# A change to a kernel

A Trainium2 kernel in Tile. Each change is traced through the code before it is run; then its result is given, and at the end why.

## The inputs

From the reference program:

~~~python
D_MODEL = 1024
BATCH = 1
SEQ = 1024
DEPTH = 1
CHUNK = 64
Q_BLOCK = 128
PLE_DIM = 256
GDN_HEADS = 4
GDN_DK = 128
GDN_DV = 128
GDN_CONV = 4
MLA_HEADS = 4
MLA_NOPE = 128
MLA_ROPE = 64
MLA_V = 128
MLA_Q_LORA = 384
MLA_KV_LORA = 256
ROPE_THETA = 10000.0
D_FF = 2816
FFN_CONV = 3
ALPHA = (2.0 * DEPTH) ** 0.25
BETA = (8.0 * DEPTH) ** -0.25
NORM_EPS = 1e-6
GDN_QK = GDN_HEADS * GDN_DK
GDN_VW = GDN_HEADS * GDN_DV
D_IN = 2 * GDN_QK + 2 * GDN_VW + 2 * GDN_HEADS + MLA_Q_LORA + MLA_KV_LORA + MLA_ROPE
D_MIX = GDN_VW + MLA_HEADS * MLA_V
kernel_name = "hybrid_gdn_mla_convffn_deepnorm"
_drawn_inputs = setup_inputs
def setup_inputs(seed: int = 0) -> dict:
    key = jax.random.key(seed)
    ks = jax.random.split(key, 24)
    f32 = jnp.float32
    L = DEPTH
    def nrm(k, shape, scale):
        return jax.random.normal(k, shape, f32) * scale
    dt = jnp.exp(jax.random.uniform(ks[5], (L, GDN_HEADS), f32, math.log(1e-3), math.log(1e-1)))
    return {
        "x": nrm(ks[0], (BATCH, SEQ, D_MODEL), 1.0),
        "p": nrm(ks[1], (L, BATCH, SEQ, PLE_DIM), 1.0),
        "w_in": nrm(ks[2], (L, D_MODEL, D_IN), D_MODEL ** -0.5),
        "gdn_conv_w": nrm(ks[3], (L, GDN_CONV, 2 * GDN_QK + GDN_VW), GDN_CONV ** -0.5),
        "gdn_a_log": jnp.log(jax.random.uniform(ks[4], (L, GDN_HEADS), f32, 1.0, 16.0)),
        "gdn_dt_bias": dt + jnp.log(-jnp.expm1(-dt)),
        "gdn_norm_g": 1.0 + nrm(ks[6], (L, GDN_DV), 0.02),
        "mla_q_norm_g": 1.0 + nrm(ks[7], (L, MLA_Q_LORA), 0.02),
        "mla_w_q_up": nrm(ks[8], (L, MLA_Q_LORA, MLA_HEADS * (MLA_NOPE + MLA_ROPE)), MLA_Q_LORA ** -0.5),
        "mla_kv_norm_g": 1.0 + nrm(ks[9], (L, MLA_KV_LORA), 0.02),
        "mla_w_kv_up": nrm(ks[10], (L, MLA_KV_LORA, MLA_HEADS * (MLA_NOPE + MLA_V)), MLA_KV_LORA ** -0.5),
        "w_out": nrm(ks[11], (L, D_MIX, D_MODEL), BETA * D_MIX ** -0.5),
        "ln1_g": 1.0 + nrm(ks[12], (L, D_MODEL), 0.02),
        "ln1_b": nrm(ks[13], (L, D_MODEL), 0.02),
        "ffn_w_up": nrm(ks[14], (L, D_MODEL, 2 * D_FF), D_MODEL ** -0.5),
        "ffn_conv_w": nrm(ks[15], (L, FFN_CONV, 2 * D_FF), FFN_CONV ** -0.5),
        "ffn_conv_b": nrm(ks[16], (L, 2 * D_FF), 0.01),
        "ffn_w_down": nrm(ks[17], (L, D_FF, D_MODEL), BETA * D_FF ** -0.5),
        "ple_w_gate": nrm(ks[18], (L, D_MODEL, D_MODEL), D_MODEL ** -0.5),
        "ple_b_gate": nrm(ks[19], (L, D_MODEL), 0.01),
        "ple_w_proj": nrm(ks[20], (L, PLE_DIM, D_MODEL), BETA * PLE_DIM ** -0.5),
        "ln2_g": 1.0 + nrm(ks[21], (L, D_MODEL), 0.02),
        "ln2_b": nrm(ks[22], (L, D_MODEL), 0.02),
    }
def setup_inputs(seed=0):
    import zlib
    import numpy as np
    out = dict(_drawn_inputs(seed))
    spreads = {}
    factors = {'gdn_a_log': 2.87,
     'gdn_norm_g': 39.16,
     'mla_q_norm_g': 8.0,
     'mla_kv_norm_g': 8.0,
     'ln1_g': 2.844,
     'ln1_b': 2.722,
     'ffn_conv_b': 8.0,
     'ple_b_gate': 200.0,
     'ln2_g': 20.707,
     'ln2_b': 21.331}
    for name, (base, spread) in spreads.items():
        noise = np.random.default_rng([zlib.crc32(name.encode()), seed]).standard_normal(out[name].shape)
        drawn = base * np.exp(spread * noise) if base else spread * noise
        out[name] = __import__('jax').numpy.asarray(drawn.astype(out[name].dtype))
    for name, factor in factors.items():
        out[name] = (out[name] * factor).astype(out[name].dtype)
    return out
~~~

## The kernel

This version passes the check below. Parts that the changes do not touch are left out, as marked.

~~~python
import heapq
from contextlib import ExitStack
import numpy as np
import concourse.bass as bass
import concourse.tile as tile
from concourse import mybir
from concourse._compat import with_exitstack
F32 = mybir.dt.float32
F32R = mybir.dt.float32r
I32 = mybir.dt.int32
AF = mybir.ActivationFunctionType
ALU = mybir.AluOpType
AX = mybir.AxisListType
P = 128
SEQ = 1024
D = 1024
NH = 4
NTB = SEQ // P
NKT = D // P
# ... lines 20 to 22 left out
O_A = 2048
O_CQ = 2056
O_CKV = 2440
O_KR = 2696
# ... lines 27 to 66 left out
):
    nc = tc.nc
    xf, pf, of = x[0], p[0, 0], out[0]
    cpool = ctx.enter_context(tc.tile_pool(name="cpool", bufs=1))
    sb = ctx.enter_context(tc.tile_pool(name="sb", bufs=1))
    tiny = ctx.enter_context(tc.tile_pool(name="tiny", bufs=2))
    psum = ctx.enter_context(tc.tile_pool(name="psum", bufs=2, space=bass.MemoryType.PSUM))
    BUFS = {"s": 46, "gt": 17, "gp": 10, "raw": 3, "whi": 3, "wlo": 3}
    def sbuf(tag, shape, name, dt=F32):
        return sb.tile(shape, dt, tag=tag, bufs=BUFS[tag], name=name)
    def S(name, shape=None, dt=F32):
        return sbuf("s", shape or [P, 512], name, dt)
    def SR(name, shape=None):
        return S(name, shape, F32R)
    def H(name, shape=None, dt=F32):
        return sbuf("gt", shape or [P, 512], name, dt)
# ... lines 83 to 89 stand in the diff
    def wait(*aps):
        return max(0.0, max(ready.get(key(x[:] if not isinstance(x, bass.AP) else x), 0.0) for x in aps) - clock[0])
    def spawn(gen, delay=0.0):
        order[0] += 1
# ... lines 94 to 103 stand in the diff
        delay = next(gen, None)
        if delay is not None:
            spawn(gen, delay)
    def go():
        while events and events[0][0] <= clock[0]:
            hop()
    def until(cond):
        while not cond():
            hop()
    def settle(*aps):
        while events and wait(*aps) > 0.0 and events[0][0] < clock[0] + wait(*aps):
            hop()
    def finish():
        while events:
            hop()
    def book(engine, cost, delay, outs, ins):
        near = delay if engine == "pe" else 0.0
        at = max([clock[0], busy.get(engine, 0.0)]
                 + [ready.get(k, 0.0) - (near if writer.get(k) is engine else 0.0) for k in outs + ins])
        busy[engine] = at + cost
        for k in outs:
            ready[k], writer[k] = at + cost + delay, engine
        for k in outs + ins:
            used[k] = max(used.get(k, 0.0), at + cost + delay)
        return at + cost
    class Engine:
        def __init__(self, engine, fixed, rate, pinned=True):
            self.engine, self.fixed, self.rate, self.pinned = engine, fixed, rate, pinned
        def __getattr__(self, name):
            f = getattr(self.engine, name)
            def call(*a, **k):
                ins = f(*a, **k)
                if self.pinned and pins[0]:
                    tc.keep_in_program_order(ins)
                aps = [(n, x if isinstance(x, bass.AP) else x[:]) for n, x in list(enumerate(a)) + list(k.items())
                       if isinstance(x, bass.AP) or hasattr(x, "tensor")]
# ... lines 140 to 146 stand in the diff
                    for x in outs:
                        ready[x] = used[x]
                else:
                    book(self.engine, self.fixed + int(np.prod(shape[1:])) * self.rate, 0.12, outs, ins_)
            return call
# ... lines 152 to 155 left out
    def on_pe(ins, cost, o, *ops):
        clock[0] = book("pe", cost, 0.15, [key(o)], [key(x) for x in ops])
        if pins[1]:
            tc.keep_in_program_order(ins)
    def mm(o, a, b, start=True, stop=True, **k_):
        n = int(np.prod(b.shape[1:]))
        k = 1.0 if b.dtype == F32R else 4.0
        on_pe(nc.tensor.matmul(o, a, b, start=start, stop=stop, **k_), max((k - 1.0) * a.shape[-1] / 1900.0, n * k / 2370.0), o, a, b)
    def tr(o, a, i):
        on_pe(nc.tensor.transpose(o, a, i), 0.107, o, a)
    def bank(tag, shape, name):
        y = psum.tile(shape, F32, tag=tag, name=name)
        k = key(y[:])
        banks[tag].append(k)
        ready[k] = used.get(banks[tag].pop(0), 0.0)
        return y
    def room(*tags):
        return max(0.0, max(used.get(banks[t][0], 0.0) for t in tags) - clock[0])
    def A(name):
        return bank("A", [P, 1024], name)
    def B(name, shape=None):
        return bank("B", shape or [P, 512], name)
    def G(name, shape=None):
# ... lines 179 to 181 left out
    def f32(ap):
        return ap.bitcast(F32)
    def split(hi, lo, src, sub=None):
        act.copy(hi, src)
        (sub or dve).tensor_tensor(lo, src, f32(hi), op=ALU.subtract)
# ... lines 187 to 195 left out
    def split_w(src, shape, name, sub=None):
# ... lines 197 to 201 left out
    def prepare(w, src, shape, name, tags=("raw", "whi", "wlo")):
# ... lines 203 to 210 left out
    def mm3(outs, nk, w_hi, w_lo, r_hi, r_lo, order=((0,), (1,), (2,))):
# ... lines 212 to 222 left out
        for _ in range(3):
# ... lines 224 to 227 left out
    def inverse_root(y, h, e=None, between=()):
# ... lines 229 to 231 left out
        for _ in range(3):
# ... lines 233 to 239 left out
            else:
                dve.scalar_tensor_tensor(y, u, 1.5, y, op0=ALU.subtract, op1=ALU.mult)
# ... lines 242 to 244 left out
    def load_x(t):
        y = sbuf("gp", [P, 1024], f"xr{t}")
        sync.dma_start(out=y, in_=xf[t * P:(t + 1) * P])
        xr.append(y)
    xq = [[None] * 4, [None] * 4]
    def load_xq(i):
        for t in range(4):
            xq[i][t] = H(f"xq{i}{t}")
            sync.dma_start(out=xq[i][t], in_=xf[t * P:(t + 1) * P, i * 512:i * 512 + 512])
    load_xq(1)
    mats = S("mats", [P, 4, P])
# ... lines 256 to 264 left out
    nc.gpsimd.dma_start(out=gab[:, 0:4], in_=gdn_dt_bias.partition_broadcast(P).rearrange("p o h -> p (o h)"))
    nc.gpsimd.dma_start(out=gab[:, 4:8], in_=gdn_a_log.partition_broadcast(P).rearrange("p o h -> p (o h)"))
    junk = cpool.tile([P, P], F32, name="junk")
    w_in_v = w_in[0].rearrange("(k p) f -> p k f", p=P)
    cols_of = {"rab": [(O_KR, 64), (O_A, 8)]}
# ... lines 270 to 278 stand in the diff
    place = [-1]
    def prepare_job(j):
        name, cols = jobs[j]
        src, at = [], 0
        for c0, n in cols:
            src.append((lambda raw, at=at, n=n: raw[:, :, at:at + n], w_in_v[:, :, c0:c0 + n]))
            at += n
        yield from prepare(w_of[j], src, [P, NKT, at], name)
    def load_pair(f, half):
        raw = sbuf("raw", [P, 2, 4, P], f"win{f}_{half}")
        for n, name in enumerate(couples[f]):
            (c0, m), = cols_of[name]
            sync.dma_start(out=raw[:, n], in_=w_in_v[:, 4 * half:4 * half + 4, c0:c0 + m])
        pair_d[f][half] = raw
    def pair_operand(n):
        f, name = seq[n]
        d = pair_d[f]
        if name in ("P5", "P6") and "s" not in d:
            a11, a21, a12, a22 = d[0][:, 0], d[0][:, 1], d[1][:, 0], d[1][:, 1]
            d["s"] = H(f"win_s{f}", [P, 4, P])
            yield wait(d[1])
            pool.tensor_tensor(a21, a11, a21, op=ALU.subtract)
            pool.tensor_tensor(d["s"], a22, a21, op=ALU.subtract)
            pool.tensor_tensor(a11, d["s"], a11, op=ALU.add)
            pool.tensor_tensor(a12, a12, d["s"], op=ALU.subtract)
        half, i = {"P1": (0, 0), "P2": (1, 0), "P5": (0, 0), "P3": (1, 0), "P7": (0, 1), "P4": (1, 1), "P6": (None, None)}[name]
        src = d["s"] if half is None else d[half][:, i]
        w = sbuf(("whi", "wlo")[n % 2], [P, 2, 4, P], f"win{f}{name}", F32R)
        yield wait(d["s"] if half is None else d[half])
        act.copy(w[:, 0], src)
        yield wait(w)
        dve.tensor_tensor(w[:, 1], src, f32(w[:, 0]), op=ALU.subtract)
        d[name] = w
    def pair_operands():
        for n in range(len(seq)):
            while n > place[0] + 3:
                yield 0.3
            f, name = seq[n]
            for m in (n, n + 2):
                if m < len(seq) and seq[m][1] in ("P1", "P2") and int(seq[m][1] == "P2") not in pair_d[seq[m][0]]:
                    load_pair(seq[m][0], int(seq[m][1] == "P2"))
# ... lines 320 to 322 left out
    spawn(prepare_job(0))
    go()
    load_xq(0)
    spawn(prepare_job(1))
    go()
    for t in range(4, NTB):
        load_x(t)
    spawn(prepare_job(2))
    go()
    rows1 = S("rows1", [54, P])
    sync.dma_start(out=rows1[0:48], in_=gdn_conv_w[0].rearrange("t (f p) -> (t f) p", p=P))
    sync.dma_start(out=rows1[48:49], in_=gdn_norm_g)
    sync.dma_start(out=rows1[49:52], in_=mla_q_norm_g[0].rearrange("(f p) -> f p", p=P))
    sync.dma_start(out=rows1[52:54], in_=mla_kv_norm_g[0].rearrange("(f p) -> f p", p=P))
    xh = [[None, None] for _ in range(NKT)]
# ... lines 338 to 343 stand in the diff
        split(xh[k][hf], xl[k][hf], ps)
    def first_sums(i):
        for k in range(4 * i, 4 * i + 4):
            y = low["T4" if i else "T1", k % 4] = (H if i else S)(f"x{'T4' if i else 'T1'}{k % 4}")
            pool.tensor_tensor(y, f32(xh[k][0]), f32(xl[k][0]), op=ALU.add)
    def part_x(name, m):
        src = low.pop((name, m))
        hi = (HR if name == "T3" else SR)(f"x{name}h{m}")
        lo = (SR if name in ("T1", "T2") else HR)(f"x{name}l{m}")
        act.copy(hi, src)
        yield wait(hi)
        dve.tensor_tensor(lo, src, f32(hi), op=ALU.subtract)
        xb[name][m] = hi, lo
    ps0, ps1 = A("rab"), A("k0")
    pieces = {}
    nc.vector.memset(junk, 0.0)
    for _ in range(8):
        mm(ps1[:, 0:P], junk, junk)
    def transpose_xq(i):
        for k in range(4 * i, 4 * i + 4):
            pieces[k] = (B, G)[k % 2](f"xT0{k}")
# ... lines 365 to 375 left out
    for _ in range(WARM):
        tr(ps1[:, 384:512], xq[1][3][:, 0:P], ident)
    ks = (4, 5, 6, 7, 0, 1, 2, 3)
    for k in ks[0:4]:
        if k == 6:
            until(lambda: len(w_of[0]) == 2)
        split_x(0, k, pieces[k])
    spawn(lower_half())
    def second_half():
        yield wait(*xr)
        for k in range(NKT):
            m = k % 4
            ps = (B, G)[k % 2](f"xT1{k}")
# ... lines 389 to 394 stand in the diff
            if k < 4:
                sums = [("T1", "T3", "T1")]
            else:
                sums = [("T3", "T2", "T3"), ("T2", "T2", "T1"), ("T4", "T4", "T2")]
            for o, a, b in sums:
                pool.tensor_tensor(low[o, m], low[a, m], low[b, m], op=ALU.subtract)
            yield max(0.5, room("BG"[1 - k % 2]))
        for n, k, hf in (("B11", 0, 0), ("B21", 4, 0), ("B22", 4, 1)):
            xb[n] = [(xh[k + m][hf], xl[k + m][hf]) for m in range(4)]
# ... lines 404 to 410 left out
    spawn(second_half())
    spawn(matrices(), 2.0)
    vec1 = cpool.tile([P, 54], F32, name="vec1")
    def vectors():
        yield max(wait(rows1), room("B"))
        pv = B("pv1", [P, 54])
        tr(pv, rows1, ident[0:54, 0:54])
        dve.tensor_copy(vec1, pv)
    spawn(vectors(), 8.0)
    def x_part(x, k, hf):
        until(lambda: x[k][hf] is not None)
        return x[k][hf]
    def run_half(j, ps, hf):
        until(lambda: len(w_of[j]) == 2 and xh[-1][hf] is not None)
        hi, lo = w_of[j]
        m = hi.shape[2]
        mm3([ps[0:m, hf * 512:hf * 512 + 512]], NKT, lambda k: hi[:, ks[k]], lambda k: lo[:, ks[k]],
            lambda k, i: x_part(xh, ks[k], hf), lambda k, i: x_part(xl, ks[k], hf), ((0, 2, 1),) if j == 0 else ((0,), (1,), (2,)))
    def pair_product(n):
        f, name = seq[n]
# ... lines 431 to 438 stand in the diff
        bank_, block = TERMS[name]
        w, ps = d.pop(name), d[bank_]
        first = name in ("P1", "P2", "P5")
        for k in range(4):
            until(lambda: xb[block][k] is not None)
            h, l = xb[block][k]
            for i, (a, b) in enumerate(((0, h), (1, h), (0, l))):
                settle(w, b)
                mm(ps, w[:, a, k], b, start=first and k == i == 0, stop=k == 3 and i == 2, skip_group_check=not first)
                go()
    takers = {}
    def pair_after(n):
        f, name = seq[n]
        d, (a, b) = pair_d[f], couples[f]
        if name == "P1":
            if f == len(couples) - 1:
                d["C1"] = [S(f"c11_{f}"), S(f"c12_{f}")]
            else:
                y = sbuf("gp", [P, 2, 512], f"c1_{f}")
                d["C1"] = [y[:, 0], y[:, 1]]
            act.copy(d["C1"][0], d["X"])
        elif name == "P2":
            dve.tensor_add(d["C1"][0], d["Y"], d["C1"][0])
            takers[a[:-1]](a, "a", 0, d["C1"])
        elif name == "P5":
            d["C22"] = H(f"c22_{f}")
            act.copy(d["C22"], d["Y"])
        elif name == "P6":
            act.copy(d["C1"][1], d["X"])
        elif name == "P3":
            dve.tensor_add(d["C1"][1], d["Y"], d["C1"][1])
            takers[a[:-1]](a, "a", 1, d["C1"])
        elif name == "P7":
            dve.tensor_add(d["C22"], d["X"], d["C22"])
            takers[b[:-1]](b, "b", 1, [None, d["C22"]])
        else:
            takers[b[:-1]](b, "b", 0, [d["X"], d["C22"]])
    gs = cpool.tile([P, 11, NTB, NH], F32, name="gs")
    beta, nbe, egc, erev, etot, rq, g_t, tmp32, kss, br, bk = (gs[:, i] for i in range(11))
    g_hi = cpool.tile([P, NTB, NH], F32R, name="g_hi")
    g_lo = cpool.tile([P, NTB, NH], F32R, name="g_lo")
    krr = S("krr")
    abT = [None, None]
    done = set()
    def post_rab(hf, c):
        abT[hf] = H(f"abT{hf}", [8, 512])
        act.copy(abT[hf], c[64:72])
        act.copy(krr[64 * hf:64 * hf + 64], c[0:64])
        if hf == 1:
            spawn(gates())
    def gates():
        yield max(wait(*abT), room("B"))
# ... lines 491 to 493 left out
        xa, ua, za, z2, bexp = kss, br, bk, erev, etot
# ... lines 495 to 497 left out
        dve.tensor_tensor(xa, abp[:, :, 0:4], gab[:, None, 0:4].broadcast_to([P, NTB, NH]), op=ALU.add)
# ... lines 499 to 503 left out
        dve.tensor_mul(z2, za, za)
        dve.tensor_scalar(tmp32, z2, 2.0 / 15.0, 2.0 / 13.0, op0=ALU.mult, op1=ALU.add)
        for c in (11.0, 9.0, 7.0, 5.0, 3.0, 1.0):
            dve.tensor_mul(tmp32, tmp32, z2)
# ... lines 508 to 510 left out
        dve.scalar_tensor_tensor(g_t, tmp32, -1.0, ea[:, None, :].broadcast_to([P, NTB, NH]), op0=ALU.mult, op1=ALU.mult)
        dve.tensor_copy(g_hi, g_t)
        dve.tensor_sub(g_lo, g_t, f32(g_hi))
        yield max(wait(g_t), room("B"))
        cum = B("cum", [P, 3, NTB * NH])
        g_flat = g_t.rearrange("p t h -> p (t h)")
        mm(cum[:, 0], utri, g_flat, start=True, stop=True)
        mm(cum[:, 1], trist, g_flat, start=True, stop=True)
        mm(cum[:, 2], ones, g_flat, start=True, stop=True)
        act.activation(gs[:, 2:5].rearrange("p a t h -> p a (t h)"), cum, AF.Exp)
        dve.scalar_tensor_tensor(nbe, beta, -1.0, egc, op0=ALU.mult, op1=ALU.mult)
        done.add("gates")
    kd_d = tc.dram_tile([NTB, P, 512], F32, name="kd_d")
    ee_d = tc.dram_tile([NTB, P, 2, 512], F32, name="ee_d")
    qv_d = tc.dram_tile([4, NH, P, SEQ], F32, name="qv_d")
# ... lines 526 to 531 stand in the diff
        return col.unsqueeze(2).broadcast_to([P, NH, P])
    def sumsq(dst, ps):
        for h in range(NH):
            act.activation(junk, ps[:, h * P:(h + 1) * P], AF.Square, accum_out=dst[:, h:h + 1])
    hs = [slice(h * P, (h + 1) * P) for h in range(NH)]
    blk = [(t // 4, slice((t % 4) * P, (t % 4 + 1) * P)) for t in range(NTB)]
    def taps_of(f):
        return [vec1[:, (3 - i) * 12 + f:(3 - i) * 12 + f + 1] for i in range(4)]
# ... lines 540 to 542 left out
    def conv(f, y, src):
        act.activation(y, src, AF.Identity, scale=taps_of(f)[0])
# ... lines 545 to 548 left out
    def silu(y, src):
        while "decay" not in done:
# ... lines 551 to 553 left out
    live = set()
    def conv_taker(f_of, out_of, then):
        ys = {}
        def take(name, role, hf, c):
            f = f_of(name)
            def halves():
                if name not in ys:
                    while name[0] != "k" and len(live) > 1:
                        yield 0.3
                    if name not in ys:
                        if name[0] != "k":
                            live.add(name)
                        ys[name] = out_of(name)
                y = ys[name]
# ... lines 568 to 573 stand in the diff
                for i in {("a", 0): (0,), ("a", 1): (1,), ("b", 1): (), ("b", 0): (0, 1)}[role, hf]:
                    yield from silu(y[i], y[i])
                    then(name, i, y[i])
                    if (role, i) in (("a", 1), ("b", 1)):
                        live.discard(name)
            spawn(halves())
        return take
    kt = []
    for h in range(NH):
        pair = sbuf("gp", [P, 2, 512], f"kt{h}")
        kt.append([pair[:, 0], pair[:, 1]])
    flat = lambda v: v.rearrange("p t h -> p (t h)")
    def keep_key(name, hf, y):
        sync.dma_start(out=qv_d[3, int(name[1]), :, hf * 512:hf * 512 + 512], in_=y)
        done.add(f"{name}{hf}")
    take_k = conv_taker(lambda name: 4 + int(name[1]), lambda name: kt[int(name[1])], keep_key)
    lms = {}
    ees = {}
    def decay(t):
        whole = sbuf("gp", [P, 2, 512], f"gg{t}", F32R)
        gg = whole[:, 0], whole[:, 1]
        for y, g_, e in zip(gg, (g_hi, g_lo), (pool, dve)):
            e.tensor_tensor(heads(y), trist.unsqueeze(1).broadcast_to([P, NH, P]), bc(f32(g_[:, t])), op=ALU.mult)
        tag = "BG"[t % 2]
        yield max(wait(whole, maskr), room(tag))
        tp = (B, G)[t % 2](f"tp{t}")
        mm(tp, identr, maskr.unsqueeze(1).broadcast_to([P, NH, P]), stop=False)
        for i, y in enumerate(gg):
            mm(tp, utrir, y, start=False, stop=i == 1)
        ees[t] = sbuf("gp", [P, 2, 512], f"ee{t}")
        act.activation(ees[t][:, 0], tp, AF.Exp)
        yield max(wait(ees[t]), room("GB"[t % 2]))
        ep = (G, B)[t % 2](f"etp{t}")
        for h in range(NH):
            tr(ep[:, hs[h]], ees[t][:, 0, hs[h]], ident)
        act.copy(ees[t][:, 1], ep)
        yield wait(ees[t])
        sync.dma_start(out=ee_d[t], in_=ees[t])
        done.add(f"decay{t}")
    def decays():
        while "gates" not in done:
            yield 0.5
        for t in range(NTB):
            spawn(decay(t))
            while f"decay{t - 1}" not in done and t > 0:
                yield 0.2
        while f"decay{NTB - 1}" not in done:
# ... lines 621 to 628 stand in the diff
            yield room("GB"[t % 2])
            ps = (G, B)[t % 2](f"kt_ps{t}")
            for h in range(NH):
                tr(ps[:, hs[h]], kt[h][hf][:, c], ident)
# ... lines 633 to 657 stand in the diff
        lb = sbuf("gp", [P, 32, 32], "lb")
        lv = l_d.rearrange("t h (i r c) -> i (t h) r c", i=4, c=P)
        for i in range(4):
            sync.dma_start(out=lb[32 * i:32 * i + 32], in_=lv[i, :, :, 32 * i:32 * i + 32])
        tb_ = sbuf("gp", [P, 32, 32], "tb_")
# ... lines 663 to 665 left out
        for j in range(31):
            n, m = 31 - j, j + 1
            tv = H(f"sv_tmp{j}")[:, 0:n * m].rearrange("p (a b) -> p a b", b=m)
            pool.tensor_tensor(tv, lb[:, m:, j:j + 1].broadcast_to([P, n, m]),
                                    tb_[:, j:j + 1, 0:m].broadcast_to([P, n, m]), op=ALU.mult)
            pool.tensor_tensor(tb_[:, m:, 0:m], tb_[:, m:, 0:m], tv, op=ALU.subtract)
# ... lines 672 to 677 left out
        done.add("solved")
    def inverses():
        while "solved" not in done:
            yield 0.5
        for j in range(NTB // 2):
            pair = l_pairs[j] = sbuf("gp", [P, 2, 512], f"l{j}")
            for i in range(2):
                lms[2 * j + i] = pair[:, i]
                sync.dma_start(out=heads(pair[:, i]), in_=l_d[2 * j + i].rearrange("h (p c) -> p h c", c=P))
            aux = sbuf("whi", [P, 32, 32], f"solved{j}"), sbuf("wlo", [64, 2, 2, NH, 64], f"turned{j}")
            for i, d in enumerate((tb_d, ub_d)):
                v = d.rearrange("(b i) (r s) -> (i r) b s", i=4, s=32)
                sync.dma_start(out=aux[0][:, 8 * i:8 * i + 8], in_=v[:, 8 * j:8 * j + 8])
            yield wait(pair, aux[0]) + 3.0
            yield from inverse(j, *aux)
    l_pairs = {}
    def inverse(j, aux, aux2):
# ... lines 695 to 706 left out
        act.copy(ti[0:32, :, :, 0:32], tw[0:32])
        act.copy(ti[32:64, :, :, 32:64], tw[32:64])
        for i in range(2, 4):
            act.copy(u[32 * i:32 * i + 32, :, :, 32 * i:32 * i + 32], uw[32 * i:32 * i + 32])
        yield max(wait(nw, ti), room("G"))
        pu = G(f"inv_u{j}", [P, 2, NH, 64])
        for t, h in th:
            mm(pu[0:32, t, h, 0:32], tw[0:32, t, h], nw[0:32, t, h])
            mm(pu[32:64, t, h, 32:64], nw[0:32, t, h], tw[0:32, t, h])
            mm(pu[64:96, t, h, 0:32], tw[64:96, t, h], nw[64:96, t, h])
# ... lines 717 to 720 left out
        yield max(wait(u), room("B"))
        pw2 = B(f"inv_w2{j}", [64, 2, NH, 64])
        for t, h in th:
            mm(pw2[:, t, h], u[64:128, t, h, 0:64], u[64:128, t, h, 64:128])
        act.mul(nw2, pw2, -1.0)
        act.copy(u[0:32, :, :, 0:32], uw[0:32])
        act.copy(u[32:64, :, :, 32:64], uw[32:64])
        pool.memset(u[32:64, :, :, 0:32], 0.0)
        pool.memset(u[64:128, :, :, 0:64], 0.0)
        yield max(wait(nw2, ti), room("G"))
        pu2 = G(f"inv_u2{j}", [64, 2, NH, 64])
        for t, h in th:
            mm(pu2[:, t, h], ti[:, t, h], nw2[:, t, h])
        dve.tensor_copy(u[0:64, :, :, 64:128], pu2)
# ... lines 735 to 751 stand in the diff
            mm(qk[:, hs[h]], kc[:, hs[h]], qc[:, hs[h]])
        dve.tensor_mul(et, qk, et)
        qp = G(f"qt_ps{t}")
        for h in range(NH):
            tr(qp[:, hs[h]], qc[:, hs[h]], ident)
        ss = T("q_ss", NH)
        sumsq(ss, qp)
        yield max(wait(ss, vc), room("B"))
        dve.tensor_scalar(rq[:, t], ss, EPS, P * EPS, op0=ALU.add, op1=ALU.mult)
        vp = B(f"v_ps{t}")
        for h in range(NH):
            tr(vp[:, hs[h]], vc[:, hs[h]], ident)
        dve.tensor_tensor(heads(vc), heads(vp), bc(br[:, t]), op=ALU.mult)
        chunks[t] = qc, et, vc, kd, kc
    def step(t):
        hf, c = blk[t]
        while t not in chunks or f"inverse{t // 2}" not in done:
            yield 0.3
        qc, et, r, kd, kc = chunks[t]
        state = states[t]
        if state is not None:
            yield max(wait(state, r), room("G"))
            ks = G(f"ks_ps{t}")
            for h in range(NH):
                mm(ks[:, hs[h]], kc[:, hs[h]], state[:, hs[h]])
            for h in range(NH):
                dve.scalar_tensor_tensor(r[:, hs[h]], ks[:, hs[h]], nbe[:, t, h:h + 1], r[:, hs[h]], op0=ALU.mult, op1=ALU.add)
        yield max(wait(r), room("G"))
        vnp = G(f"vn_ps{t}")
# ... lines 781 to 784 left out
        if t < NTB - 1:
            yield max(wait(vn, kd), room("G"))
# ... lines 787 to 789 left out
            new = H(f"state{t}")
# ... lines 791 to 800 left out
    def chunk_out(t, qc, et, vn, state):
# ... lines 802 to 809 left out
        yield max(wait(o, vn), room("B"))
# ... lines 811 to 824 left out
        pool.tensor_tensor(heads(o), heads(o), bc(f2), op=ALU.mult)
        zc = load_chunk("zc", 2, t)
        yield max(wait(o, zc), room("B"))
# ... lines 828 to 832 left out
        sync.dma_start(out=mix_d[t // 4, :, :, (t % 4) * P:(t % 4 + 1) * P], in_=heads(zc))
    def scan():
        while not all(f"{n}{h}{hf}" in done for n in "vqz" for h in range(NH) for hf in range(2)) or "projected" not in done:
            yield 0.5
        yield wait(qv_d, ee_d, kd_d)
        act.activation(junk[:, 0:1], junk[:, 0:1], AF.Exp)
        spawn(chunk(0))
        spawn(chunk(1), 2.0)
        for t in range(NTB):
            yield from step(t)
    def out_pair(name):
        y = sbuf("gp", [P, 2, 512], f"{name}_out")
        return y[:, 0], y[:, 1]
    def keep(name, hf, y):
        sync.dma_start(out=qv_d["vqz".index(name[0]), int(name[1]), :, hf * 512:hf * 512 + 512], in_=y)
        done.add(f"{name}{hf}")
    takers["v"] = conv_taker(lambda name: 8 + int(name[1]), out_pair, keep)
    takers["q"] = conv_taker(lambda name: int(name[1]), out_pair, keep)
    def take_z(name, role, hf, c):
        y = c[hf]
        if role == "b" and hf == 0:
            y = H(f"{name}_{hf}")
            act.copy(y, c[hf])
        def gate():
            yield from silu(y, y)
            keep(name, hf, y)
        spawn(gate())
# ... lines 860 to 902 stand in the diff
            mm(ss[:, t:t + 1], tot[name, t // 4][:, (t % 4) * P:(t % 4 + 1) * P], ones[:, 0:1])
        v = T("c_v", NTB)
        dve.tensor_scalar(v, ss, 1.0 / n, EPS, op0=ALU.mult, op1=ALU.add)
        rsqrt(rs, v, NTB, pool)
    def query_factors():
        yield max(wait(tot["cq", 0], tot["cq", 1]), room("B"))
        token_factors("cq", q_f, 3 * P)
        pool.tensor_scalar(q_f, q_f, SCALE, 0.0, op0=ALU.mult, op1=ALU.add)
    def compress_norm():
        rs = T("c_rs", NTB)
        yield max(wait(tot["ckv", 0], tot["ckv", 1]), room("B"))
        token_factors("ckv", rs, 2 * P)
        yield wait(rs)
        for hf in range(2):
            dg = tot["ckv", hf].rearrange("p (t c) -> p t c", c=P)
            dve.tensor_tensor(dg, ident.unsqueeze(1).broadcast_to([P, 4, P]),
                              rs[:, hf * 4:hf * 4 + 4].unsqueeze(2).broadcast_to([P, 4, P]), op=ALU.mult)
        for hf in range(2):
            yield max(wait(tot["ckv", hf]), room("G"))
            rows = G(f"ckv_rs{hf}")
            mm(rows, ones, tot["ckv", hf])
            for f in range(2):
                y = raws[f][hf]
                dve.scalar_tensor_tensor(y, y, vec1[:, 52 + f:53 + f], rows, op0=ALU.mult, op1=ALU.mult)
            yield wait(y)
            for f in range(2):
                ckh[f][hf], ckl[f][hf] = SR(f"ckvh{f}_{hf}"), SR(f"ckvl{f}_{hf}")
                act.copy(ckh[f][hf], raws[f][hf])
# ... lines 931 to 934 left out
    ckh, ckl, cqh, cql = ([[None, None] for _ in range(n)] for n in (2, 2, 3, 3))
# ... lines 936 to 943 left out
        for hf in halves:
            q_rot[h][hf] = SR(f"q_rot{h}_{hf}")
            sync.dma_start(out=f32(q_rot[h][hf]), in_=rot_d[hf, :, :, 32 * h:32 * h + 32].rearrange("n i p c -> (n i) p c"))
    def load_rope(new):
        for hf in range(2):
            for lst, i in ((cos, 0), (sin, 1)):
                y = new(f"rope{i}{hf}")
                sync.dma_start(out=y, in_=c_rope[i, :, hf * 512:hf * 512 + 512])
                lst.append(y)
# ... lines 953 to 966 left out
    def split_keys():
        for hf in range(2):
            hh, ll = SR(f"k_hh{hf}"), SR(f"k_ll{hf}")
            at, to = slice(64 * hf, 64 * hf + 64), slice(64 - 64 * hf, 128 - 64 * hf)
            split(hh[at], ll[at], krr[at], pool)
            yield wait(hh)
            sync.dma_start(out=f32(hh[to]), in_=f32(hh[at]))
            yield wait(ll)
            sync.dma_start(out=f32(ll[to]), in_=f32(ll[at]))
            k_hh.append(hh)
            k_ll.append(ll)
            yield 2.0
    def query_parts(i):
        ps = up_ps(f"qr{i}", 3, cqh, cql)
        y = [H(f"qr{i}{hf}") for hf in range(2)]
        for hf in range(2):
# ... lines 983 to 1010 left out
    def src_kn(h):
# ... lines 1012 to 1014 left out
    def src_qr(i):
        return [(lambda raw, k=k: raw[:, k].rearrange("p (h c) -> p h c", c=32), wq_v[:, k, :, 128 + 32 * i:160 + 32 * i]) for k in range(3)], [P, 3, P]
    up_w = {}
    def prepare_up(name, what, i, tags=("raw", "whi", "wlo")):
        up_w[name] = []
        src, shape = what(i)
        spawn(prepare(up_w[name], src, shape, f"w{name}", tags))
# ... lines 1022 to 1024 left out
    def value_pair(h):
        wh, wl = ready_w(f"v{h}")
        values[h // 2] = []
        for t2 in range(NTB // 2):
# ... lines 1029 to 1038 left out
            values[h // 2].append(v)
    def up_ps(name, nk, chi, clo):
        hi, lo = ready_w(name)
        ps = A(name)
# ... lines 1043 to 1045 left out
    def split_up(oh, ol, name, ps):
        yield UPW
        for hf in range(2):
            a, b = SR(f"{name}h{hf}"), SR(f"{name}l{hf}")
            src = ps[:, hf * 512:hf * 512 + 512]
            act.copy(a, src)
            yield wait(a)
            dve.tensor_tensor(b, src, f32(a), op=ALU.subtract)
            oh.append(a)
            ol.append(b)
    def up(name, nk, chi, clo, small=False):
        oh, ol = [], []
        if not small:
            spawn(split_up(oh, ol, name, up_ps(name, nk, chi, clo)))
            return oh, ol
        hi, lo = ready_w(name)
        for hf in range(2):
            src = (B, G)[hf](f"{name}{hf}")
            mm3([src], nk, lambda k: hi[:, k], lambda k: lo[:, k], lambda k, i: chi[k][hf], lambda k, i: clo[k][hf])
            a, b = SR(f"{name}h{hf}"), SR(f"{name}l{hf}")
            split(a, b, src)
# ... lines 1067 to 1116 stand in the diff
    prepare_up("kn1", src_kn, 1)
    keys[0] = up("kn0", 2, ckh, ckl, True)
    spawn(query_factors())
    prepare_up("qn1", src_qn, 1)
    rps = [query_parts(0)]
    rps.append(query_parts(1))
    for hf in range(2):
        spawn(rotate_queries(rps, hf))
    queries[0] = up("qn0", 3, cqh, cql)
    prepare_up("v0", src_v, 0)
    queries[1] = up("qn1", 3, cqh, cql)
    value_pair(0)
    until(lambda: len(k_ll) == 2)
# ... lines 1130 to 1151 left out
        hf = qb // 4
        ps = A(f"s{h}_{qb}")
# ... lines 1154 to 1165 left out
    def transposed(h, qq, j2):
        pt = (G, B, G)[j2 % 3](f"pt{h}_{qq}_{j2}", [P, 2, 256])
        a, b = HR(f"pth{h}_{qq}_{j2}", [P, 2, 256]), HR(f"ptl{h}_{qq}_{j2}", [P, 2, 256])
        last = j2 == qq
# ... lines 1170 to 1243 left out
        for _ in range(min(n, len(fill))):
# ... lines 1245 to 1269 left out
        for _ in a:
# ... lines 1271 to 1307 left out
        (last or pool).tensor_tensor(r, r, b, op=ALU.add)
    for k2 in range(2, 4):
# ... lines 1310 to 1316 left out
        ps = A(f"hT{hf}{k2}")
# ... lines 1318 to 1374 left out
        hf, c = t // 4, slice((t % 4) * P, (t % 4 + 1) * P)
# ... lines 1376 to 1430 left out
        elif name in ("P1", "P2"):
# ... lines 1432 to 1465 left out
    def gate_product(n):
# ... lines 1467 to 1474 left out
        ps, (hi, lo) = chains_w[q, chain], parts_w.pop(n)
# ... lines 1476 to 1483 left out
        i, j, new, then = {"P1": (0, 0, True, False), "P2": (0, 0, False, True), "P5": (1, 1, True, False), "P6": (0, 1, True, False),
# ... lines 1485 to 1494 left out
        hf, c = t // 4, slice((t % 4) * P, (t % 4 + 1) * P)
        ps = (B, G)[t % 2](f"pp{q}{t}")
# ... lines 1497 to 1504 left out
    for step, k2 in HT1:
# ... lines 1506 to 1541 left out
        src = {"P1": a11, "P2": a12, "P5": d.get("s"), "P6": d.get("s"), "P3": a12, "P7": a21, "P4": a22}[name]
# ... lines 1543 to 1551 left out
        ps, w, first = d[bank_][:, 0:512], d.pop(name), name in ("P1", "P2", "P5")
# ... lines 1553 to 1559 left out
    def conv(f, n, y, src):
        taps, bias = conv_taps(f, n)
        act.activation(y, src, AF.Identity, scale=taps[0], bias=bias)
# ... lines 1563 to 1565 left out
        taps, _ = conv_taps(f, n)
# ... lines 1567 to 1604 left out
    def down_part(ps, gT, wd, t, dh, ks, cols=slice(0, 512)):
        c, hf = slice((t % 4) * P, (t % 4 + 1) * P), t // 4
# ... lines 1607 to 1661 left out
        _, _, chain, i, dh = shares[name]
# ... lines 1663 to 1687 left out
        src = ffn_w_down[0][f * P:(f + 1) * P] if n else g_d[f]
# ... lines 1689 to 1694 left out
    def down_last(gT, wd, g, b):
# ... lines 1696 to 1721 left out
        for t in range(NTB):
            r, end = acc[t], t == NTB - 1
# ... lines 1724 to 1834 left out
def kernel(**inputs):
# ... lines 1836 to 1841 left out
    for name, a in given + [("c_mats", mats), ("c_rope", rope)]:
        arrays[f"in_{name}_dram"] = a
        args.append(nc.dram_tensor(f"in_{name}_dram", a.shape, mybir.dt.from_np(a.dtype), kind="ExternalInput").ap())
    for i, (shape, dtype) in enumerate(_OUTS):
        dt = mybir.dt.from_np(np.dtype(dtype))
        args.append(nc.dram_tensor(f"out_{i}_dram", shape, dt, kind="ExternalOutput").ap())
# ... lines 1848 to 1852 left out
~~~

## The check

Each version is built for the chip and then run in the instruction-level simulator with its race detector on. The run must end, and the outputs must be finite and agree with the reference within bounds. A version can fail by a data race, a semaphore race, a deadlock, NaN or inf, wrong values, a read of memory that it has not written, or a refusal by the build. The simulator fills memory that was never written with NaN and refuses most reads of bytes that still belong to an earlier tile. Tile gives a tile its slot at its first write; tiles of one tag take their slots in the order in which the code first writes them, while other ready work may be reordered; a deadlock over slots is found when the kernel is built.

## Change 1, to the kernel above

~~~diff
--- before.py
+++ after.py
@@ -83,7 +83,7 @@
     def HR(name, shape=None):
         return H(name, shape, F32R)
     clock, events, order, pins = [0.0], [], [0], [True, True]
-    busy, ready, used, writer = {}, {}, {}, {}
+    busy, ready, used, writer, drams = {}, {}, {}, {}, set()
     banks = {t: [None, None] for t in "ABG"}
     def key(ap):
         return ap.tensor.name
@@ -94,10 +94,6 @@
         heapq.heappush(events, (clock[0] + delay, order[0], gen))
     def hop():
         t, _, gen = heapq.heappop(events)
-        if clock[0] > 3000.0:
-            import traceback
-            print("STUCK", done, live, [(g.__name__, g.gi_frame.f_lineno) for _, _, g in events], seq[place[0]], flush=True)
-            raise SystemError("stuck")
         clock[0] = max(clock[0], t)
         start(gen)
     def start(gen):
@@ -140,7 +136,7 @@
                 outs, ins_ = ([key(x) for n, x in aps if (n in (0, "out", "accum_out")) == o] for o in (True, False))
                 shape = aps[0][1].shape
                 if name == "dma_start":
-                    end = book(self.engine, 0.5, 0.0, [], ins_ + outs)
+                    end = book(self.engine, 0.5, 0.0, [], ins_ + [x for x in outs if x not in drams])
                     busy["dma"] = max(busy.get("dma", 0.0), end + 0.6) + int(np.prod(shape)) / 9e4
                     for x in outs + ins_:
                         used[x] = busy["dma"] + 1.0
@@ -270,9 +266,9 @@
     cols_of |= {f"k{h}": [((4 + h) * P, P)] for h in range(NH)} | {f"v{h}": [((8 + h) * P, P)] for h in range(NH)}
     cols_of |= {f"z{h}": [(O_Z + h * P, P)] for h in range(NH)} | {f"q{h}": [(h * P, P)] for h in range(NH)}
     cols_of |= {f"ckv{f}": [(O_CKV + f * P, P)] for f in range(2)} | {f"cq{f}": [(O_CQ + f * P, P)] for f in range(3)}
-    jobs = [(name, cols_of[name]) for name in ("rab", "k0", "k1", "z0", "k2", "k3")]
+    jobs = [(name, cols_of[name]) for name in ("rab", "k0", "k1", "k2", "k3", "ckv0", "ckv1", "cq0", "cq1", "cq2")]
     w_of = [[] for _ in jobs]
-    couples = [("z1", "z2"), ("z3", "v0"), ("v1", "v2"), ("v3", "q0"), ("q1", "q2"), ("q3", "ckv0"), ("ckv1", "cq0"), ("cq1", "cq2")]
+    couples = [("z0", "z1"), ("z2", "z3"), ("v0", "v1"), ("v2", "v3"), ("q0", "q1"), ("q2", "q3")]
     TERMS = {"P1": ("X", "B11"), "P2": ("Y", "B21"), "P5": ("Y", "T1"), "P6": ("X", "T2"), "P3": ("Y", "B22"), "P7": ("X", "T3"), "P4": ("X", "T4")}
     seq = [(f, name) for f in range(len(couples)) for name in ("P1", "P2", "P6", "P5", "P7", "P3", "P4")]
     pair_d = [{} for _ in couples]
@@ -338,6 +334,12 @@
     xl = [[None, None] for _ in range(NKT)]
     xb = {n: [None] * 4 for n in ("B11", "B21", "B22", "T1", "T2", "T3", "T4")}
     low = {}
+    b12_d = tc.dram_tile([2, 4, P, 512], F32, name="b12_d")
+    def reload_x():
+        for k in range(4):
+            xh[k][1], xl[k][1] = (SR(f"x{n}again{k}") for n in "hl")
+            for i, y in enumerate((xh[k][1], xl[k][1])):
+                sync.dma_start(out=f32(y), in_=b12_d[i, k])
     def split_x(hf, k, ps):
         R = HR if hf and k < 4 else SR
         xh[k][hf], xl[k][hf] = R(f"xh{k}{hf}"), R(f"xl{k}{hf}")
@@ -389,6 +391,9 @@
             for t in range(4):
                 tr(ps[:, t * P:(t + 1) * P], xr[t][:, k * P:(k + 1) * P], ident)
             split_x(1, k, ps)
+            if k < 4:
+                for i, y in enumerate((xh[k][1], xl[k][1])):
+                    sync.dma_start(out=b12_d[i, k], in_=f32(y))
             name = "T3" if k < 4 else "T2"
             y = low[name, m] = S(f"x{name}{m}")
             act.copy(y, ps)
@@ -431,8 +436,9 @@
         d = pair_d[f]
         place[0] = n
         if "X" not in d:
-            if f > 1 and couples[f - 2][1][:-1] in "kvq":
-                until(lambda: f"conv {couples[f - 2][1]}" in done)
+            last = couples[f - 2][1] if f > 1 else f"k{2 + f}"
+            if last[0] in "kvq":
+                until(lambda: f"conv {last}" in done)
             y = A(f"pair{f}")
             d["X"], d["Y"] = y[:, 0:512], y[:, 512:1024]
         until(lambda: name in d)
@@ -526,6 +532,7 @@
     l_d = tc.dram_tile([NTB, NH, P * P], F32, name="l_d")
     tb_d = tc.dram_tile([P, 1024], F32, name="tb_d")
     ub_d = tc.dram_tile([P, 1024], F32, name="ub_d")
+    drams.update(key(x[:]) for x in (kd_d, ee_d, qv_d, l_d))
     def heads(ap):
         return ap.rearrange("p (h c) -> p h c", c=P)
     def bc(col):
@@ -568,6 +575,7 @@
                 yield from conv(f, y[hf], c[hf])
                 if role == "a" and hf == 1:
                     conv_edge(f, y[1], c[0])
+                    done.add(f"conv {name}")
                 if role == "b" and hf == 0:
                     conv_edge(f, y[1], c[0])
                     done.add(f"conv {name}")
@@ -621,8 +629,15 @@
             yield 0.2
         done.add("decay")
         spawn(rotate_keys())
+    def put(kd, t):
+        yield wait(kd)
+        sync.dma_start(out=kd_d[t], in_=kd)
+    def load_decays(j):
+        y = sbuf("gp", [P, 2, 512], f"lm{j}")
+        sync.dma_start(out=y, in_=ee_d[2 * j:2 * j + 2, :, 0].rearrange("t p c -> p t c"))
+        return y
     def key_products():
-        while not all(f"k{h}{hf}" in done for h in range(NH) for hf in range(2)) or "decay" not in done or place[0] < 1:
+        while not all(f"k{h}{hf}" in done for h in range(NH) for hf in range(2)) or "decay" not in done:
             yield 0.5
         for t in range(NTB):
             hf, c = blk[t]
@@ -633,25 +648,29 @@
             kd = H(f"kd{t}")
             sumsq(kss[:, t], ps)
             dve.tensor_tensor(heads(kd), heads(ps), bc(erev[:, t]), op=ALU.mult)
-            yield wait(kd, kss)
-            sync.dma_start(out=kd_d[t], in_=kd)
+            spawn(put(kd, t))
         pool.tensor_scalar(kss, kss, EPS, 1.0, op0=ALU.add, op1=ALU.mult)
         rsqrt(flat(br), flat(kss), NTB * NH, pool)
         for y, a, b in ((bk, br, br), (br, br, beta), (nbe, nbe, bk), (bk, bk, beta)):
             pool.tensor_tensor(y, a, b, op=ALU.mult)
-        for t in range(NTB):
-            hf, c = blk[t]
-            yield max(wait(bk), room("BG"[t % 2]))
-            kkp = (B, G)[t % 2](f"kk_ps{t}")
-            lm = H(f"lm{t}")
-            sync.dma_start(out=lm, in_=ee_d[t, :, 0])
-            for h in range(NH):
-                mm(kkp[:, hs[h]], kt[h][hf][:, c], kt[h][hf][:, c])
+        loaded = [load_decays(0), load_decays(1)]
+        for j in range(NTB // 2):
+            lm = loaded[j]
+            for i in range(2):
+                t = 2 * j + i
+                hf, c = blk[t]
+                yield max(wait(bk), room("BG"[i]))
+                kkp = (B, G)[i](f"kk_ps{t}")
+                for h in range(NH):
+                    mm(kkp[:, hs[h]], kt[h][hf][:, c], kt[h][hf][:, c])
+                yield wait(lm, kkp)
+                for h in range(NH):
+                    dve.scalar_tensor_tensor(lm[:, i, hs[h]], kkp[:, hs[h]], bk[:, t, h:h + 1], lm[:, i, hs[h]], op0=ALU.mult, op1=ALU.mult)
             yield wait(lm)
-            for h in range(NH):
-                dve.scalar_tensor_tensor(lm[:, hs[h]], kkp[:, hs[h]], bk[:, t, h:h + 1], lm[:, hs[h]], op0=ALU.mult, op1=ALU.mult)
-            yield wait(lm)
-            sync.dma_start(out=l_d[t].rearrange("h (p c) -> p h c", c=P), in_=heads(lm))
+            for i in range(2):
+                sync.dma_start(out=l_d[2 * j + i].rearrange("h (p c) -> p h c", c=P), in_=heads(lm[:, i]))
+            if j < 2:
+                loaded.append(load_decays(j + 2))
         yield wait(l_d)
         spawn(solve())
     def solve():
@@ -735,17 +754,23 @@
         done.add(f"inverse{j}")
     qv_v = qv_d.rearrange("a h p t -> a p h t")
     mix_d = tc.dram_tile([4, P, 4, 512], F32, name="mix_d")
-    def load_chunk(name, a, t, new=H):
-        y = new(f"{name}{t}")
+    def load_chunk(name, a, t):
+        y = H(f"{name}{t}")
         sync.dma_start(out=heads(y), in_=qv_v[a, :, :, t * P:(t + 1) * P])
         return y
-    chunks, states, outs = {}, [None], []
+    chunks, states, kcs = {}, [None], {}
     def chunk(t):
         hf, c = blk[t]
         et, kd = H(f"etc{t}"), H(f"kdc{t}")
         sync.dma_start(out=et, in_=ee_d[t, :, 1])
         sync.dma_start(out=kd, in_=kd_d[t])
-        qc, vc, kc = load_chunk("qc", 1, t), load_chunk("vc", 0, t), load_chunk("kc", 3, t, S)
+        qc, vc = load_chunk("qc", 1, t), load_chunk("vc", 0, t)
+        if t % 2 == 0:
+            y = sbuf("gp", [P, 2, 512], f"kc{t}")
+            for i in range(2):
+                kcs[t + i] = y[:, i]
+                sync.dma_start(out=heads(y[:, i]), in_=qv_v[3, :, :, (t + i) * P:(t + i + 1) * P])
+        kc = kcs[t]
         yield max(wait(qc, et, kc), room("B", "G"))
         qk = B(f"qk_ps{t}")
         for h in range(NH):
@@ -860,43 +885,40 @@
     takers["z"] = take_z
     raws, tot = {}, {}
     q_f = cpool.tile([P, NTB], F32, name="q_f")
-    tot_of = {}
-    def squares(name, f, hf, src):
-        if name not in tot_of:
-            tot_of[name] = sbuf("gp", [P, 2, 512], f"{name}_tot")
-        if (name, hf) not in tot:
-            tot[name, hf] = tot_of[name][:, hf]
-            act.activation(tot[name, hf], src, AF.Square)
-            return
-        sq = H(f"{name}q{f}_{hf}")
-        act.activation(sq, src, AF.Square)
-        dve.tensor_add(tot[name, hf], tot[name, hf], sq)
-    def take_ckv(name, role, hf, c):
-        f = int(name[-1])
-        if role == "a":
-            raws[f] = c
-        elif hf == 1:
-            whole = sbuf("gp", [P, 2, 512], name)
-            raws[f] = [whole[:, 0], whole[:, 1]]
-        if role == "b":
-            act.copy(raws[f][hf], c[hf])
-        squares("ckv", f, hf, raws[f][hf])
-    takers["ckv"] = take_ckv
-    def take_cq(name, role, hf, c):
-        f, g = int(name[-1]), vec1[:, 49 + int(name[-1]):50 + int(name[-1])]
-        if cqh[f][0] is None:
-            for lst, n in ((cqh, "h"), (cql, "l")):
-                if f == 0:
-                    whole = sbuf("gp", [P, 2, 512], f"cq{n}{f}", F32R)
-                    lst[f] = [whole[:, 0], whole[:, 1]]
-                else:
-                    lst[f] = [SR(f"cq{n}{f}_{i}") for i in range(2)]
-        act.mul(cqh[f][hf], c[hf], g)
-        dve.scalar_tensor_tensor(cql[f][hf], c[hf], g, f32(cqh[f][hf]), op0=ALU.mult, op1=ALU.subtract)
-        squares("cq", f, hf, c[hf])
-        if name == "cq2" and hf == 0:
-            done.add("cq")
-    takers["cq"] = take_cq
+    def squares(name, f, hf, ps):
+        sq = S(f"{name}q{f}_{hf}")
+        act.activation(sq, ps, AF.Square)
+        if f:
+            dve.tensor_add(tot[name, hf], tot[name, hf], sq)
+        else:
+            tot[name, hf] = sq
+    def post_ckv(f):
+        def post(hf, ps):
+            if hf == 0:
+                whole = sbuf("gp", [P, 2, 512], f"ckv{f}")
+                raws[f] = [whole[:, 0], whole[:, 1]]
+            c = slice(hf * 512, hf * 512 + 512)
+            act.copy(raws[f][hf], ps[:, c])
+            squares("ckv", f, hf, ps[:, c])
+        return post
+    def post_cq(f):
+        def post(hf, ps):
+            if hf == 0:
+                for lst, n in ((cqh, "h"), (cql, "l")):
+                    if f == 0:
+                        whole = sbuf("gp", [P, 2, 512], f"cq{n}{f}", F32R)
+                        lst[f] = [whole[:, 0], whole[:, 1]]
+                    else:
+                        lst[f] = [SR(f"cq{n}{f}_{i}") for i in range(2)]
+                return
+            y, g = [ps[:, i * 512:i * 512 + 512] for i in range(2)], vec1[:, 49 + f:50 + f]
+            for i in range(2):
+                act.mul(cqh[f][i], y[i], g)
+            for i in range(2):
+                dve.scalar_tensor_tensor(cql[f][i], y[i], g, f32(cqh[f][i]), op0=ALU.mult, op1=ALU.subtract)
+            for i in range(2):
+                squares("cq", f, i, y[i])
+        return post
     def token_factors(name, rs, n):
         ss = B(f"{name}_ss", [P, NTB])
         for t in range(NTB):
@@ -1067,50 +1089,71 @@
             oh.append(a)
             ol.append(b)
         return oh, ol
-    z0 = sbuf("gp", [P, 2, 512], "z0_out")
     def post(j, hf, c):
-        name = jobs[j][0]
         if j == 0:
             post_rab(hf, c[hf])
-        elif name == "z0":
-            act.copy(z0[:, hf], c[hf])
-            take_z("z0", "a", hf, [z0[:, 0], z0[:, 1]])
         else:
-            take_k(name, "a", hf, c)
+            take_k(jobs[j][0], "a", hf, c)
     for hf in range(2):
         for j, ps in ((0, ps0), (1, ps1)):
             run_half(j, ps, hf)
             if hf == 1:
                 for i in range(2):
-                    post(j, i, [ps[0:jobs[j][1][0][1] + 8 if j == 0 else P, n * 512:n * 512 + 512] for n in range(2)])
+                    post(j, i, [ps[0:72 if j == 0 else P, n * 512:n * 512 + 512] for n in range(2)])
         if hf == 0:
             spawn(prepare_job(3))
             spawn(decays())
             spawn(key_products())
             spawn(scan())
-    spawn(inverses())
-    for j in range(2, len(jobs)):
+            spawn(inverses())
+    def run_job(j, late=None):
+        if j in (3, 4):
+            until(lambda: f"conv {jobs[j - 2][0]}" in done)
+        if j in (5, 6):
+            until(lambda: f"conv {couples[j - 7][1]}" in done)
         ps = A(jobs[j][0])
         for hf in range(2):
-            if hf == 0 and j + 2 < len(jobs):
+            if hf == 0 and j + 2 < (5 if j < 5 else len(jobs)):
                 spawn(prepare_job(j + 2))
-            if hf == 0 and j == len(jobs) - 1:
+            if hf == 0 and j == 4:
+                load_pair(0, 0)
+                load_pair(0, 1)
                 spawn(pair_operands())
             run_half(j, ps, hf)
         for hf in range(2):
-            post(j, hf, [ps[:, 0:512], ps[:, 512:1024]])
+            if late:
+                late(hf, ps)
+            else:
+                post(j, hf, [ps[:, 0:512], ps[:, 512:1024]])
+    for j in range(2, 5):
+        run_job(j)
     spawn(last_sums())
     for n in range(len(seq)):
+        if seq[n] == (len(couples) - 1, "P7"):
+            spawn(prepare_job(5))
+        if seq[n] == (len(couples) - 1, "P3"):
+            spawn(prepare_job(6))
+            reload_x()
         pair_product(n)
         pair_after(n)
-        if seq[n] == (len(couples) - 1, "P2"):
+    done.add("projected")
+    for j in range(5, 8):
+        run_job(j, post_ckv(j - 5) if j < 7 else post_cq(0))
+        if j == 6:
             spawn(compress_norm())
-    done.add("projected")
     prepare_up("kn0", src_kn, 0)
-    load_rope(S)
-    spawn(split_keys())
-    prepare_up("qr0", src_qr, 0, ("s", "s", "s"))
-    prepare_up("qr1", src_qr, 1, ("s", "s", "s"))
+    ps2 = [A("cq1"), A("cq2")]
+    for hf in range(2):
+        for i in range(2):
+            run_half(8 + i, ps2[i], hf)
+            if hf == 1:
+                for n in range(2):
+                    post_cq(1 + i)(n, ps2[i])
+        if hf == 0:
+            load_rope(S)
+            spawn(split_keys())
+            prepare_up("qr0", src_qr, 0, ("s", "s", "s"))
+            prepare_up("qr1", src_qr, 1, ("s", "s", "s"))
     until(lambda: len(up_w["kn0"]) == 2)
     prepare_up("qn0", src_qn, 0)
     until(lambda: "ckv" in done)
~~~

### Trace

Step 1. The hunks, in order.
- `drams` set is added; the stuck print in `hop` goes; `book` for `dma_start` omits DRAM outputs that are in `drams`.
- `jobs` becomes rab, k0..k3, ckv0, ckv1, cq0..cq2; `couples` shrinks to six (z, v, q).
- `b12_d` [2,4,P,512] and `reload_x`: 8 new "s" tiles; `second_half` stores `xh`/`xl`[k<4][1].
- `pair_product`: bank "A" guard from `k2`, `k3` or the couple two back.
- `conv k*` is marked done.
- `key_products`: `put` is spawned per `kd`; `lm` moves from "gt" to "gp" in pairs.
- `kc` moves from "s" to "gp" pairs.
- `squares`, `post_ckv`, `post_cq` replace the takers; squares use "s".
- `run_job`; ckv and cq run after the pairs, from the split x.

Step 2. The clock model. `drams` and `book` alter only the cost bookkeeping and so the issue order; the data dependencies belong to Tile. No memory is touched here.

Step 3. Bank "A" (2 slots of [P,1024], 4 KiB each, so 4 banks). First writes: rab 0, k0 1, k1 0, k2 1, k3 0, pair0 1, pair1 0, pair2 1, ..., pair5 0, ckv0 1, ckv1 0. Does k2 take k0's slot before k0's convs are issued? `until(lambda: f"conv {jobs[j - 2][0]}" in done)` with j=3 names k0, j=4 names k1. pair0 names `k2`, pair1 `k3`. j=5 gives `couples[-2][1]` = q1 (pair4), j=6 gives `couples[-1][1]` = q3 (pair5). The names exist: role "a", hf 1 now adds `conv {name}`. Each reuse follows the reads in issue order.

Step 4. `key_products` lost `place[0] < 1`. Could `kd` in "gt" meet the 8 B12 tiles still in use? The loop needs `k30` and `k31` in `done`, and k3 is posted after job 4's `run_half`, which is the last read of the old B12 tiles. Closed by that order. Within the `lm` loop, `load_decays(j + 2)` comes after `lm` j's stores, so two are live: with kt 4, two `c1` and two outs (`len(live) > 1`), "gp" reaches 10 of 10.

Step 5. `put`: can chunk t read `kd_d[t]` before its store is issued? `scan` starts only after every v, q, z is done and "projected"; `put` is delayed only by `wait(kd)`. The store comes first in the modelled order, and the DRAM tile carries the dependency.

Step 6. `b12_d` is written for k 0..3 in `second_half`, and `reload_x` reads it much later. Shapes are [P,512] on both sides, with `f32(y)` on both. No unwritten byte is read.

Step 7. What does moving ckv and cq behind the pairs do to tag "s"? `BUFS` is unchanged: 46. The "s" tiles during the pairs:
- `split_x`: `R = HR if hf and k < 4 else SR`. hf 0: 8 k × 2 = 16. hf 1, k 4..7: 8. Total 24.
- `part_x`: T1 hi and lo are SR, 8; T2 hi and lo, 8; T4 hi only, 4 (`lo` is HR); T3 none. Total 20.
- `mats` [P,4,P]: 1. `krr`: 1, read later by `split_keys`.
Sum 24 + 20 + 2 = 46. `rows1` is gone after `vectors`, and the `low` tiles after their splits. The sum equals `BUFS["s"]` exactly.

Step 8. Is `mats` live then? The lines that name `utri`, `trist`, `ones` out of it are left out. A [P,4,P] tile holds four matrices; `token_factors` uses `ones[:, 0:1]` after the pairs. The exact sum of 46 fits that reading, though it is not proved by a printed line.

Step 9. The last couple, f = 5. `pair_after` for P1: `if f == len(couples) - 1: d["C1"] = [S(f"c11_{f}"), S(f"c12_{f}")]`, then `act.copy(d["C1"][0], d["X"])`. This branch was not edited. Before the change, the last P1 was the last reader of B11 (`xh[0..3][0]`, `xl[0..3][0]`), so 8 slots came free by then. Now jobs 5 to 9 call `run_half`, which reads `x_part(xh, ks[k], hf)` for every k and both halves: B11, B21 and B22 all remain live past the pairs. Only B12 is reloaded. So c11 is a 47th tile.

Step 10. Might another "s" tile free itself meanwhile? Order within f: P1, P2, P6, P5, P7, P3, P4.
- T2 is last read in P6, which writes "X" with start=True at k=0. P6 must follow `act.copy(C1[0], X)`, the reader of P1's result, and that copy waits for a slot.
- T1 is last read in P5, which writes "Y" after `dve.tensor_add(C1[0], Y, C1[0])` of P2, itself behind the same copy. P5 also stands behind P6 in the pinned TensorE order.
- T4 is read in P4, later on the same queue.
- `krr` is read by `split_keys`, spawned after the pairs; x by jobs 5 to 9, after the pairs; `mats` by the normalisation.
So c11's first write waits for a release, and every release waits for c11's copy: a cycle. c12 (written after P6) would not matter, as T2's 8 slots would be free by then.

Step 11. Remaining places. `reload_x` takes 8 "s" tiles before the last P3, when T1 and T2 (16 slots) would be free; they fit. The `squares` tile `sq` for f=0 becomes `tot` and f=1 adds into it: written before read. `post_cq` with hf 0 only allocates, and hf 1 does both halves. `compress_norm` indexes `raws[f][hf]`, set by `post_ckv`. Operands are ScalarE or VectorE on PSUM, with a single PSUM input each. No fault there.

Step 12. Weighing. The slot cycle in "s" follows from the printed tags, lifetimes and 46 slots on every schedule that keeps the pinned order; its one soft point is the lifetime of `mats`, since without it c11 would be the 46th tile. No other fault was found. The forecast is a deadlock over slots, found when the kernel is built, at the last couple's `c11_5`.

Verdict before the run: it deadlocks (chance of passing: 21 in 100).

### Result

The version deadlocked.

~~~text
DeadlockException: Deadlock detected!
Tile c11_5_2021 (needed by I-2023, InstTensorCopy from kernel.py::131) is waiting for a slot of tag 's' of pool 'sb' (bufs=46); all of that tag's slots are held by krr_183, mats_77, xT1h0_566, xT1h1_588, xT1h2_603, xT1h3_914, xT1l0_567, xT1l1_589, xT1l2_604, xT1l3_915, xT2h0_459, xT2h1_515, xT2h2_535, xT2h3_553, xT2l0_460, xT2l1_516, xT2l2_536, xT2l3_554, xT4h0_936, xT4h1_942, xT4h2_957, xT4h3_966, xh00_229, xh10_233, xh20_237, xh30_241, xh40_159, xh41_363, xh50_163, xh51_380, xh60_171, xh61_398, xh70_175, xh71_412, xl00_230, xl10_234, xl20_238, xl30_242, xl40_160, xl41_364, xl50_164, xl51_381 [cut]
If the tiles on a line above must be live at the same time, raise bufs= for their tag or give some of them another tag.
  line 1891, in kernel: with tile.TileContext(nc) as tc:
~~~

## Trying a fix

Steps 7 to 10 found this fault. The message names c11_5 waiting on tag "s", bufs=46; the printed holders are krr, mats and T1, T2, T4 and x tiles, and the list is cut. In pair_after the last couple alone needs S; it should take the "gp" pair of every other couple.

~~~diff
--- before.py
+++ after.py
@@ -458,9 +458,6 @@
         d, (a, b) = pair_d[f], couples[f]
         if name == "P1":
-            if f == len(couples) - 1:
-                d["C1"] = [S(f"c11_{f}"), S(f"c12_{f}")]
-            else:
-                y = sbuf("gp", [P, 2, 512], f"c1_{f}")
-                d["C1"] = [y[:, 0], y[:, 1]]
+            y = sbuf("gp", [P, 2, 512], f"c1_{f}")
+            d["C1"] = [y[:, 0], y[:, 1]]
             act.copy(d["C1"][0], d["X"])
         elif name == "P2":
~~~

The first copy of couple 5 no longer asks for a 47th "s" tile, so P6 and P5 can follow and free T2 and T1. Pool sizes stay the same. The risk moves to "gp": four kt, two lm, two c1 and two outs already make 10 of 10, and l0 to l3 or the later ckv and cq pairs may overlap c1_5. The "s" count after the pairs is also close to 46, so a hidden second deadlock is possible, though a pass is likelier. Chance of passing: 71 in 100.

The patched version deadlocked.

~~~text
DeadlockException: Deadlock detected!
Tile cq1_hi_2375 (needed by I-2376, InstTensorCopy from kernel.py::131) is waiting for a slot of tag 'whi' of pool 'sb' (bufs=3); all of that tag's slots are held by ckv1_hi_2262, cq0_hi_2320, solved1_2246.
If the tiles on a line above must be live at the same time, raise bufs= for their tag or give some of them another tag.
  line 1888, in kernel: with tile.TileContext(nc) as tc:
~~~

### A second try, on top of the first

The first cause was right and c11_5 is gone; a fault it hid now shows. cq1_hi waits for a slot of "whi", bufs=3, held by ckv1_hi, cq0_hi and solved1. run_job(6) spawns prepare_job(8) before its own products are issued, so ckv1, cq0 and cq1 fill three slots, and inverse takes a fourth as solved1. The products of inverse 1 likely stand before the rest of ckv1's on the pinned TensorE and need ScalarE copies behind the one into cq1_hi: a cycle. Pairs look ahead by two operands a tag, which left room for inverse; the longer job list in `jobs`, run behind the pairs, does not. The "wlo" tile turned1 has the same count. Job 7 (ckv0, ckv1, cq0) and kn0 beside cq1 and cq2 repeat it, so jobs from 7 on must wait for the last inverse.

~~~diff
--- before.py
+++ after.py
@@ -275,4 +275,6 @@
     place = [-1]
     def prepare_job(j):
+        while j > 6 and f"inverse{NTB // 2 - 1}" not in done:
+            yield 0.3
         name, cols = jobs[j]
         src, at = [], 0
~~~

While inverses run, "whi" and "wlo" hold ckv0, ckv1 and one inverse tile each; afterwards cq0, cq1, cq2 or cq1, cq2, kn0, three at most. The inverses need nothing of jobs 7 to 9, so the polling ends. The new order lets chunks start earlier relative to the cq jobs: "gp" could reach l0 to l3, ckv, cq and two kc pairs, 10 of 10, and "s" stays near 46. A further hidden slot fault is the main doubt. Chance of passing: 60 in 100.

The patched version passed the check.

The run confirms that the two patches together pass in the simulator; the patched version was not run on a chip. The second cures the slot fault but adds more order than needed: cq0, cq1 and cq2 are prepared only after `inverse3`, which gives up that overlap and part of the look-ahead. Holding back job 7 is not proven necessary, since cq0_hi already had its slot. The place of the inverse's products in the cycle was guessed from left-out lines.

## Why change 1 failed

Tile gives a slot at the first write, and a tile keeps it until its last use; the rule comes from Tile's slots and from the messages. A first write deadlocks when every holder's last use is ordered behind that same write. Before the change the last couple's P1 was the last reader of B11, and that release protected the unedited `S(f"c11_{f}")`.

The second fault is the same rule on "whi", with three slots. A job being multiplied, two prepared ahead and one tile of an inverse make four. Before the change the look-ahead of `run_job` had no counterpart behind the pairs: ckv and cq went through `pair_operands`, whose `while n > place[0] + 3` keeps two operands to a tag and leaves the third slot to the inverse.

The "gp" pair removes the first demand. The wait in `prepare_job` keeps the cq weights out until the inverses have issued their last reads.

On a chip. The build stops while the instructions are being ordered, so no program exists and nothing reaches a chip.

The trace in hindsight. The forecast was right. Step 9 decided it, on the 46 counted in step 7. The trace did not count "whi" and "wlo", where the moved jobs met the inverses. Step 11's "No fault there" speaks of the places that it lists, but step 12's "No other fault was found" left this second slot cycle unseen.

Two steps are false in a detail. Step 3 lists rab as the first write of tag "A" and k0 as the second; the warm-up `mm(ps1[:, 0:P], junk, junk)` writes k0's tile before any `run_half` writes rab's, so those two come in the other order, and the verdict does not depend on it. Step 10 says P6 "writes "X" with start=True at k=0"; the code has `first = name in ("P1", "P2", "P5")`, so P6 runs with start False throughout and adds onto P1's sum. It still writes X after the copy reads it, so the cycle stands.

The doubt of steps 8 and 12 is settled: `mats` is among the holders.

Step 4's "the last read of the old B12 tiles" rests partly on the body of `last_sums`, which is left out. Step 7's end of the `low` tiles also leans on left-out `lower_half` and `last_sums` lines.

To carry over. When a change moves work past a point where tiles used to be released, or beside other work that shares a tag, recount that tag's live tiles at every later first write, including look-ahead loads and allocations in unedited branches that relied on the release.
